# A change to a kernel

A Trainium2 kernel in raw Bass. Each change is traced through the code before it is run; then its result is given, and at the end why.

## The inputs

From the reference program:

~~~python
D_MODEL = 1024
BATCH = 1
SEQ = 128
DEPTH = 2
DEC_BATCH = 1
DEC_SEQ = 256
PAST_LEN = 128
GRID_W = 64
BLOCK = 128
ROPE_BASE = 10000.0
EPS = 1e-6
NEG_INF = -1e30
N_MOD = 6
POOL_WINDOWS = (2, 4, 8, 16)
POOL_GROUPS = 4
POOL_GROUP_DIM = 128
POOL_WIDTH = POOL_GROUPS * POOL_GROUP_DIM
SWA_HEADS = 8
SWA_KV_HEADS = 2
SWA_GROUP = SWA_HEADS // SWA_KV_HEADS
SWA_HEAD_DIM = 64
SWA_WINDOW = 128
MLA_HEADS = 8
MLA_Q_RANK = 384
MLA_KV_RANK = 256
MLA_NOPE_DIM = 64
MLA_ROPE_DIM = 32
MLA_QK_DIM = MLA_NOPE_DIM + MLA_ROPE_DIM
MLA_V_DIM = 64
N_BRANCHES = 3
BRANCH_A_WIDTH = POOL_WIDTH
BRANCH_B_WIDTH = SWA_HEADS * SWA_HEAD_DIM
BRANCH_C_WIDTH = MLA_HEADS * MLA_V_DIM
IN_WIDTHS = (POOL_WIDTH, SWA_HEADS * SWA_HEAD_DIM, SWA_KV_HEADS * SWA_HEAD_DIM,
             SWA_KV_HEADS * SWA_HEAD_DIM, MLA_Q_RANK, MLA_KV_RANK, MLA_ROPE_DIM,
             N_BRANCHES * D_MODEL)
IN_WIDTH = sum(IN_WIDTHS)
N_EXPERTS = 16
EXPERT_HIDDEN = 1024
CAPACITY_FACTOR = 2
~~~

The reference program's inputs, by name, type and shape:

~~~text
x_prompt: float32 [1, 128, 1024]
x_sample: float32 [1, 256, 1024]
cache_swa_k: float32 [1, 2, 128, 2, 64]
cache_swa_v: float32 [1, 2, 128, 2, 64]
cache_mla_ckv: float32 [1, 2, 128, 256]
cache_mla_krope: float32 [1, 2, 128, 32]
c: float32 [1, 1024]
c_ctx: float32 [1024]
w_mod: float32 [2, 1024, 6144]
b_mod: float32 [2, 6144]
norm1_g: float32 [2, 1024]
norm2_g: float32 [2, 1024]
w_in: float32 [2, 1024, 5024]
pool_w: float32 [2, 4, 128, 128]
pool_scale: float32 [2, 512]
swa_q_g: float32 [2, 64]
swa_k_g: float32 [2, 64]
sink: float32 [2, 8]
mla_q_norm_g: float32 [2, 384]
w_q_b: float32 [2, 384, 768]
mla_kv_norm_g: float32 [2, 256]
w_kv_b: float32 [2, 256, 1024]
mla_q_g: float32 [2, 96]
mla_k_g: float32 [2, 96]
w_br_a: float32 [2, 512, 1024]
w_br_b: float32 [2, 512, 1024]
w_br_c: float32 [2, 512, 1024]
w_out: float32 [2, 1024, 1024]
w_router: float32 [2, 1024, 16]
w_gate: float32 [2, 16, 1024, 1024]
w_up: float32 [2, 16, 1024, 1024]
w_down: float32 [2, 16, 1024, 1024]
~~~

## The kernel

This version passes the check below. Parts that the changes do not touch are left out, as marked.

~~~python
from contextlib import ExitStack
import numpy as np
import concourse.bass as bass
from concourse import mybir
F32 = mybir.dt.float32
ALU = mybir.AluOpType
ACT = mybir.ActivationFunctionType
AX = mybir.AxisListType.X
P = 128
D = 1024
KB = D // P
L = 2
T = 3
TOK = T * P
EPS = 1e-6
SH, SD = 8, 64
MH, MQ, NOPE, ROPE, MV = 8, 96, 64, 32, 64
# ... lines 18 to 22 left out
NP = NE // 2
NM = (SH + MH) // 2
UNIT = 2048
RING = 8
RINGX = 16
EARLY = (8, 10, 12)
DOUBLES = EARLY + (0, 2, 4, 6) + (14,)
# ... lines 30 to 36 stand in the diff
          ("slotno", 2 * SLOTS), ("band", 2 * P), ("ropes", 2 * 2 * SD), ("ropem", 2 * 2 * ROPE)]
CONST = {}
_at = 0
# ... lines 40 to 83 left out
            out[g, t0:t0 + n] = 1.0 / (np.clip(t + w // 2, 0, n) - np.clip(t - w // 2, 0, n))
    return out.reshape(1, 4 * TOK)
FRONT, BACK = tuple(range(KB // 2)), tuple(range(KB // 2, KB))
# ... lines 87 to 100 stand in the diff
            use(("seg", s, t), 3 * s + t)
    for k, i in enumerate((1, 3)):
        use(("mod", i), 6 + k)
# ... lines 104 to 108 left out
    use(("mod", 6), 1)
# ... lines 110 to 115 left out
    use(("mod", 7), 7)
# ... lines 117 to 121 left out
    for i in (8, 9):
        use(("mod", i), (7, 0)[i % 2])
# ... lines 124 to 144 left out
    for i in (4, 5):
        use(("mod", i), i - 1)
# ... lines 147 to 153 left out
    for name, b in ((("wo", 0, 1), 5), (("wo", 1, 1), 6), (("wo", 0, 2), 7), (("xt", 1, 0), 0), (("xt", 1, 1), 1),
                    (("wo", 1, 2), 5), (("rpart", 1), 2), (("wo", 0, 0), 6), (("xt", 2, 0), 0), (("xt", 2, 1), 1),
                    (("route", 1), 3), (("rpart", 2), 2), (("wo", 1, 0), 7), (("route", 2), 3), (("xt", 0, 0), 5),
                    (("afft", 0), 4), (("mod", 10), 6), (("xt", 0, 1), 5), (("mod", 11), 7), (("rpart", 0), 4),
                    (("route", 0), 6), (("slt", 0), 5), (("afft", 1), 6), (("slt", 1), 7), (("modb", 10, 0), 5),
                    (("modb", 11, 0), 4)):
        use(name, b)
    count, where = [0] * 8, {}
    for name, bank in uses:
# ... lines 163 to 169 stand in the diff
GROUP = [3, 3, 3, 3, 10, 2, 2, 8]
NG = NP // 2
BANKS = [m + NG * k for m, k in zip(MIXED, GROUP)]
def plan_units():
    units = []
    for i in (0, 2):
        units += [("mod", i, 0), ("mod", i, 1)]
    units += [("seg", 0, 0)]
    for i in (1, 3):
        units += [("mod", i, 0), ("mod", i, 1)]
# ... lines 180 to 182 left out
    for i in (6, 7):
        units += [("mod", i, 0), ("mod", i, 1)]
    units += [("wq", 0, 0), ("wq", 1, 0)]
    for i in (8, 9):
        units += [("mod", i, 0), ("mod", i, 1)]
    units += [("wkv", 0, 0)]
    for b in range(3):
        if b == 2:
            for i in (4, 5):
                units += [("mod", i, 0), ("mod", i, 1)]
# ... lines 193 to 223 left out
def hybrid_step(nc, a, outs):
    with ExitStack() as ctx:
        def sb(name, shape):
            return ctx.enter_context(nc.sbuf_tensor(name, shape, F32))
        def sem(name):
            return ctx.enter_context(nc.semaphore(name))
        x = sb("x", [P, T, D])
        hT = sb("hT", [P, KB, TOK])
        xn = sb("xn", [P, T, D])
# ... lines 233 to 249 left out
        rstd = sb("rstd", [P, 98])
# ... lines 251 to 305 left out
        selT = view(17536, TOK)
        hidT = view(17920, KB, P)
        osb = view(18944, D)
# ... lines 309 to 317 left out
        bank = [ctx.enter_context(nc.psum_tensor(f"bank{b}", [P, 512], F32)) for b in range(8)]
# ... lines 319 to 334 left out
        bank_full = [sem(f"bank_full{b}") for b in range(8)]
        bank_read = [sem(f"bank_read{b}") for b in range(8)]
        landed = [sem(f"landed{s}") for s in range(RINGX)]
        first_half_used = sem("first_half_used")
        x_in = sem("x_in")
# ... lines 340 to 342 left out
        out_done = sem("out_done")
# ... lines 344 to 350 left out
        xss_ready = sem("xss_ready")
        var_ready = sem("var_ready")
        rstd_ready = sem("rstd_ready")
        xn_ready = sem("xn_ready")
# ... lines 355 to 380 left out
        gsel_ready = sem("gsel_ready")
        vsel_ready = sem("vsel_ready")
        xcur_ready = sem("xcur_ready")
# ... lines 384 to 390 stand in the diff
            e.wait_ge(bank_full[b], n + 1)
            return bank[b]
        def wait_read(e, l, name):
            b, n = turn(l, name)
            e.wait_ge(bank_read[b], n + 1)
        def read(l, name, ins):
            b, _ = turn(l, name)
            ins.then_inc(bank_read[b], 1)
        def in_pair(l, b, gr, c, k):
            return l * BANKS[b] + MIXED[b] + gr * GROUP[b] + c * PAIR[b] + k
        def for_groups(e, body):
# ... lines 402 to 407 stand in the diff
        def steps(e, s):
            count = [0]
            def step(ins):
# ... lines 411 to 419 left out
        def row_of(i):
            return g2slot[:, (i - 8) * 512:(i - 7) * 512] if i in (8, 9) else modrow[:, MODROW[i], :]
# ... lines 422 to 424 left out
        def _(sp):
            sp.dma_start(cond, a["condT"]).then_inc(const_in, 16)
            sp.dma_start(const[:, :], a["const"]).then_inc(const_in, 16)
            sp.dma_start(cols[:, :, :], a["cols"]).then_inc(const_in, 16)
            sp.dma_start(x[:, 0, :], a["x_prompt"][0]).then_inc(x_in, 16)
            sp.dma_start(x[:, 1:3, :], a["x_sample"][0].rearrange("(t p) d -> p t d", p=P)).then_inc(x_in, 16)
            def wait_pair(l, gr, c, j):
                g, h = j // 2, j % 2
                if h == 0:
                    sp.wait_ge(first_half_used, l * HALVES + len(FIRSTS) + 6 * (2 * gr + c) + g + 1)
                else:
                    b = (0, 1, 2, 3, 5, 6)[g]
                    sp.wait_ge(bank_full[b], in_pair(l, b, gr, c, PROJECT[b]) + 1)
            def wait_mixing(l, u):
                if u in FIRST_AT:
                    sp.wait_ge(first_half_used, l * HALVES + FIRST_AT[u] + 1)
                else:
                    wait_full(sp, l, last_group(u))
# ... lines 443 to 447 left out
            def load_early(l):
                wait_full(sp, l, ("o", NM - 1))
                for j in range(len(EARLY)):
                    load_double(l, 0, j)
            def load_group(l, gr, first):
                for j in range(len(EARLY) if first else 0, 24):
# ... lines 454 to 458 left out
                    elif s >= RING:
                        sp.wait_ge(x_mixed, 3 * (l + 1))
                        sp.wait_ge(xss_ready, 6 * (l + 1))
# ... lines 462 to 466 left out
            for l in range(L):
                for n, u in enumerate(UNITS):
# ... lines 469 to 471 left out
                    elif l > 0:
                        wait_pair(l - 1, NG - 1, 1, 12 - ND + DOUBLES.index(s - s % 2))
                    width = unit_width(u)
                    sp.dma_start(ring[:, s, 0:width], a["w_mix"][l, n, :, 0:width]).then_inc(landed[s], 16)
                    if n == AFTER_ATTENTION:
                        load_early(l)
# ... lines 478 to 487 stand in the diff
            step = steps(pool, pool_step)
            step(nc.gpsimd.memset(mhalf[:, :], -0.5))
            nc.gpsimd.memset(wrout[:, :, :], 0.0).then_inc(pads_zero, 1)
            events = [0]
            def power(c0, n):
                events[0] += 1
                pool.wait_ge(var_ready, events[0])
                nc.gpsimd.tensor_tensor(rstd[:, c0:c0 + n], var[:, c0:c0 + n], mhalf[:, 0:n], ALU.pow)\
                    .then_inc(rstd_ready, 1)
            for l in range(L):
                if l == 0:
                    pool.wait_ge(pads_zero, 1)
                else:
                    x_final(pool, l - 1)
                loads = [
# ... lines 503 to 506 left out
                    (kT[:, TOK:512], a["ctx_kT"][l]),
                    (vtok[:, 3, :], a["ctx_v"][l]),
                    (ckvT[:, :, TOK:512], a["ctx_ckvT"][l].rearrange("(k p) t -> p k t", p=P)),
# ... lines 510 to 516 stand in the diff
                    pool.dma_start(dst, src).then_inc(layer_in, 16)
                for lo, hi in ((0, 8), (136, 152), (408, 416)):
                    step(nc.gpsimd.memset(upad[:, :, lo:hi], 0.0))
                for t in range(T):
                    power(3 + 8 * t, 8)
                for t in range(T):
                    power(27 + 4 * t, 4)
                pool.wait_ge(layer_in, 16 * NLOAD * (l + 1))
                for g in range(4):
                    wait_read(pool, l, ("u", g))
                    src, w = upad[:, g, :], 1
                    for k in range(g + 1):
                        dst = win[:, k % 2, :]
# ... lines 530 to 532 left out
                        step(nc.gpsimd.tensor_tensor(dst[:, lo:hi], src[:, lo - back:hi - back],
                                                     src[:, lo + ahead:hi + ahead], ALU.add))
                        src, w = dst, 2 * w
# ... lines 536 to 541 left out
                for t in range(T):
                    power(39 + 8 * t, 8)
# ... lines 544 to 546 left out
                pool.dma_start(gb, a["b_mod"][l, 2 * D:3 * D].partition_broadcast(P)).then_inc(gate_row_in, 16)
                pool.dma_start(g2slot[:, :], a["b_mod"][l, 5 * D:6 * D].partition_broadcast(P)).then_inc(gate_row_in, 16)
# ... lines 549 to 558 left out
                pool.wait_ge(gsel_ready, 3 * (l * NG + 1))
                values(0, 0)
                pool.wait_ge(bank_full[BANK_Y], in_pair(l, BANK_Y, 0, 0, 0) + 1)
                values(0, 1)
                with pool.Fori(1, NG) as gr:
                    pool.wait_ge(gsel_ready, 3 * (l * NG + gr + 1))
                    pool.wait_ge(bank_full[BANK_Y], in_pair(l, BANK_Y, gr - 1, 1, 0) + 1)
                    values(gr, 0)
                    pool.wait_ge(bank_full[BANK_Y], in_pair(l, BANK_Y, gr, 0, 0) + 1)
                    values(gr, 1)
        @block.scalar
        def _(act):
# ... lines 571 to 573 left out
            F(cs[:, :, :], cond, ACT.Tanh, scale=0.5).then_inc(cond_tanh, 1)
            sq = [0]
            def square(src, c0, n, more):
# ... lines 577 to 579 left out
                dst = sqb[:, b, c0:c0 + n]
                if len(src.shape) == 3:
                    dst = dst.rearrange("p (h d) -> p h d", d=src.shape[2])
                ins = F(dst, src, ACT.Square)
                if more:
                    step(ins)
                else:
                    ins.then_inc(sq_ready, 1)
# ... lines 588 to 593 stand in the diff
                    xs[0] += 1
            xs = [0]
            def mod_row(l, i):
                ps = wait_full(act, l, ("mod", i))
                read(l, ("mod", i), F(row_of(i), ps[:, :], ACT.Copy))
            def h_evac(l, name, kb):
                k = 0
                ps = wait_full(act, l, (name, kb))
                step(F(hT[:, kb, 0:P], ps[:, 0:P], ACT.Identity, scale=amp[k][:, kb, 0:1], bias=shift[k][:, kb, 0:1]))
                read(l, (name, kb), F(hT[:, kb, P:TOK], ps[:, P:TOK], ACT.Identity, scale=amp[k][:, kb, 1:2],
                                      bias=shift[k][:, kb, 1:2]))
            def h_raw(l, kb):
                ps = wait_full(act, l, ("h1", kb))
                ins = F(hT[:, kb, :], ps[:, 0:TOK], ACT.Copy)
                read(l, ("h1", kb), ins)
                wait_read(act, l, ("h1", kb))
            def h_scale(l, kb):
                for k, (lo, hi) in enumerate(((0, P), (P, TOK))):
                    F(hT[:, kb, lo:hi], hT[:, kb, lo:hi], ACT.Identity, scale=amp[0][:, kb, k:k + 1],
                      bias=shift[0][:, kb, k:k + 1]).then_inc(back_ready, 1)
            def exps(l, m, j):
                scale = SD ** -0.5 if m < SH // 2 else MQ ** -0.5
                act.wait_ge(negm_ready, 16 * l + 2 * m + j + 1)
                sa, _ = turn(l, ("sa", m, j))
                sbk, _ = turn(l, ("sb", m, j))
                step(F(prob[:, j, 0:P], bank[sa][:, 0:P], ACT.Exp, bias=negm[:, j, 0:1], scale=scale,
                       accum_out=rsum[:, j, 0:1]))
                read(l, ("sa", m, j), F(prob[:, j, P:512], bank[sa][:, P:512], ACT.Exp, bias=negm[:, j, 1:2], scale=scale,
# ... lines 622 to 625 left out
                read(l, ("sb", m, j), F(prob[:, j, 512:896], bank[sbk][:, 0:TOK], ACT.Exp, bias=negm[:, j, 2:3],
                                        scale=scale, accum_out=rsum[:, j, 2:3]))
            def gate_tanh(l, b, j):
                ps = wait_full(act, l, ("gate", b, j))
                if 8 * b + j >= 2:
# ... lines 631 to 648 stand in the diff
                for kb in BACK[1::2]:
                    h_scale(l, kb)
                for t in range(T):
# ... lines 652 to 658 left out
                for t in range(T):
                    ps = wait_full(act, l, ("seg", 2, t))
                    step(F(qctok[:, t, 256:QR], ps[:, 0:P], ACT.Copy))
                    c0 = 27 + 4 * t
                    act.wait_ge(cseg_read, 3 * l + t + 1)
                    step(F(yaT[:, 0, 0:QR], qctok[:, t, :], ACT.Square, accum_out=ss[:, c0 + 2:c0 + 3]))
                    step(F(yaT[:, 1, 0:KVR], ps[:, P:QR], ACT.Square, accum_out=ss[:, c0 + 3:c0 + 4]))
# ... lines 666 to 669 left out
                for g in range(4):
                    ps = wait_full(act, l, ("u", g))
                    step(F(upad[:, g, 8:8 + P], ps[:, 0:P], ACT.Copy))
                    read(l, ("u", g), F(upad[:, g, 152:408], ps[:, P:TOK], ACT.Copy))
                mod_row(l, 6)
                for dst, src, s in ((outs[2][0, l], ktok[:, 0, :], ktok_ready), (outs[3][0, l], vtok[:, 0, :], None),
                                    (outs[4][0, l], ckvtok[:, 0, :], ckvtok_ready), (outs[5][0, l], kr[:, 0, :], None)):
                    if s is not None:
                        act.wait_ge(s, 3 * l + 1)
                    act.dma_start(dst, src).then_inc(cache_out, 16)
# ... lines 680 to 741 left out
                def square_x(t):
                    act.wait_ge(x_mixed, 3 * l + TURN[t] + 1)
                    act.wait_ge(xss_ready, xs[0])
                    F(junk, x[:, t, :], ACT.Square, accum_out=ss[:, 95 + t:96 + t]).then_inc(xss_ready, 1)
# ... lines 746 to 756 left out
                def normal_x(t):
                    act.wait_ge(rstd_ready, NPOW * (l + 1) - T + TURN[t] + 1)
                    F(xn[:, t, :], x[:, t, :], ACT.Copy, scale=rstd[:, 95 + t:96 + t]).then_inc(xn2_ready, 1)
# ... lines 760 to 778 left out
                def gathered(gr):
                    for b in (0, 2):
                        act.wait_ge(bank_full[b], in_pair(l, b, gr, 0, 0) + 1)
                        for i in range(2):
# ... lines 783 to 786 left out
                            F(xcur[:, kb, :, CP:USED], v[:, :, CP:USED], ACT.Identity, scale=amp[k][:, kb, 1:2],
                              bias=shift[k][:, kb, 1:2]).then_inc(xcur_ready if i == 0 else bank_read[b], 1)
                def group_step(gr, more):
                    for c in range(2):
                        for h in range(2):
                            b = BANK_G[h]
                            act.wait_ge(bank_full[b], in_pair(l, b, gr, c, PROJECT[b]) + 1)
                            F(th[:, h, :], bank[b][:, :], ACT.Tanh, scale=0.5).then_inc(th_ready, 1)
                        for h in range(2):
                            act.wait_ge(bank_full[BANK_T], in_pair(l, BANK_T, gr, c, h) + 1)
                            F(hidT[:, 4 * h:4 * h + 4, :], bank[BANK_T][:, :].rearrange("p (b t) -> p b t", t=P), ACT.Copy)\
                                .then_inc(bank_read[BANK_T], 1)
                        act.wait_ge(bank_full[BANK_Y], in_pair(l, BANK_Y, gr, c, 0) + 1)
                        F(selT, bank[BANK_Y][:, 0:TOK], ACT.Copy).then_inc(bank_read[BANK_Y], 1)
# ... lines 801 to 806 left out
        def _(dve):
# ... lines 808 to 811 left out
            def variance(c0, n, width, last=True):
                ins = V.tensor_scalar(var[:, c0:c0 + n], ss[:, c0:c0 + n], 1.0 / width, EPS, ALU.mult, ALU.add)
                if last:
                    ins.then_inc(var_ready, 1)
                else:
                    step(ins)
            def wait_rstd():
                ev[0] += 1
                dve.wait_ge(rstd_ready, ev[0])
            def reduce_squares(h, d, c0):
                dve.wait_ge(sq_ready, sq[0] + 1)
                V.reduce_sum(ss[:, c0:c0 + h], sqb[:, sq[0] % 2, 0:h * d].rearrange("p (h d) -> p h d", d=d), axis=AX)\
# ... lines 824 to 826 left out
            def rotate(v, heads, width, table, last):
# ... lines 828 to 836 left out
                    o5 = rb.rearrange("p h (x y f) -> p h x y f", y=2, f=q)[:, :, :, half, :]
                    s5 = sin[:, :, half, :].unsqueeze(1).to_broadcast([P, heads, 2, q])
                    step(V.tensor_tensor(o5, v5, s5, ALU.mult))
# ... lines 840 to 849 stand in the diff
                v = ps[:, 0:4 * n].rearrange("p (b s) -> p b s", s=2)
                b0, g0 = COL_B + 24 * k, (COL_N1, COL_N2)[k]
                def col(c):
                    return cols[:, l, c + lo:c + hi].unsqueeze(2).to_broadcast([P, n, 2])
                step(V.tensor_tensor(shift[k][:, lo:hi, :], v[:, 0:n, :], col(b0), ALU.add))
                b, c = turn(l, ("modcol", name))
                V.tensor_tensor(amp[k][:, lo:hi, :], v[:, n:2 * n, :], col(b0 + KB), ALU.add).then_inc(bank_read[b], 1)
                dve.wait_ge(bank_read[b], c + 1)
                step(V.tensor_scalar(amp[k][:, lo:hi, :], amp[k][:, lo:hi, :], 1.0, None, ALU.add))
                V.tensor_tensor(amp[k][:, lo:hi, :], amp[k][:, lo:hi, :], col(g0), ALU.mult).then_inc(cols_ready, 1)
                dve.wait_ge(cols_ready, 3 * l + count)
            def h_raw(l, kb):
                ps = wait_full(dve, l, ("h1", kb))
                read(l, ("h1", kb), V.tensor_copy(hT[:, kb, :], ps[:, 0:TOK]))
                wait_read(dve, l, ("h1", kb))
            def h_scale(l, kb):
                for k, (lo, hi) in enumerate(((0, P), (P, TOK))):
                    V.tensor_scalar(hT[:, kb, lo:hi], hT[:, kb, lo:hi], amp[0][:, kb, k:k + 1], shift[0][:, kb, k:k + 1],
                                    ALU.mult, ALU.add).then_inc(back_ready, 1)
            def h_evac(l, name, kb):
                k = 0
                ps = wait_full(dve, l, (name, kb))
                step(V.tensor_scalar(hT[:, kb, 0:P], ps[:, 0:P], amp[k][:, kb, 0:1], shift[k][:, kb, 0:1], ALU.mult, ALU.add))
                read(l, (name, kb), V.tensor_scalar(hT[:, kb, P:TOK], ps[:, P:TOK], amp[k][:, kb, 1:2], shift[k][:, kb, 1:2],
                                                    ALU.mult, ALU.add))
            def merge(l, b, j):
                ps = wait_full(dve, l, ("br", b, j))
                wait_read(dve, l, ("gate", b, j))
                dst = merged[:, j, :] if b == 0 else gated
                V.scalar_tensor_tensor(dst, tanh_g[:, j % 2, :], 1.0, ps[:, 0:TOK], ALU.add, ALU.mult)\
                    .then_inc(bank_read[turn(l, ("br", b, j))[0]], 1)
                wait_read(dve, l, ("br", b, j))
                if b:
                    V.tensor_tensor(merged[:, j, :], merged[:, j, :], gated, ALU.add).then_inc(merged_ready, 1)
# ... lines 884 to 886 left out
            def maxima(l, m, j):
                sa, sbk = wait_full(dve, l, ("sa", m, j)), wait_full(dve, l, ("sb", m, j))
                if m < SH // 2:
                    step(V.tensor_tensor(sa[:, 256:TOK], sa[:, 256:TOK], band[:, 0, :], ALU.add))
                    step(V.tensor_tensor(sbk[:, 0:P], sbk[:, 0:P], band[:, 1, :], ALU.add))
# ... lines 892 to 900 left out
            def divide(l, m, j):
                wait_read(dve, l, ("sb", m, j))
                den = rsum[:, j, :]
                if m < SH // 2:
                    dve.wait_ge(sink_ready, SH * l + 2 * m + j + 1)
                    step(V.tensor_tensor(esink[:, j, :], esink[:, j, :], rsum[:, j, :], ALU.add))
# ... lines 907 to 909 left out
                    V.tensor_scalar(prob[:, j, lo:hi], prob[:, j, lo:hi], rinv[:, j, n:n + 1], None, ALU.mult)\
                        .then_inc(prob_ready, 1)
            dve.wait_ge(cond_tanh, 1)
# ... lines 913 to 927 stand in the diff
                dve.wait_ge(layer_in, 16 * NLOAD * (l + 1))
                step(V.tensor_scalar(negsink[:, :], rows[:, ROW_SINK:NROW], -1.0, None, ALU.mult))
                def row(c, heads, width):
                    return rows[:, c:c + width].unsqueeze(1).to_broadcast([P, heads, width])
                for t in range(T):
                    reduce_squares(SH, SD, 3 + 8 * t)
                    variance(3 + 8 * t, 8, SD)
                for t in range(T):
                    wait_rstd()
                    q = qtok[:, t, :].rearrange("p (h d) -> p h d", d=SD)
                    b, n = turn(l, ("seg", 0, t))
                    V.tensor_tensor(qtok[:, t, :].rearrange("p (b j d) -> p j b d", j=2, d=SD),
                                    bank[b][:, :].rearrange("p (j b d) -> p j b d", j=2, d=SD),
                                    rstd[:, 3 + 8 * t:11 + 8 * t].rearrange("p (j b) -> p j b", j=2).unsqueeze(3)
                                    .to_broadcast([P, 2, 4, SD]), ALU.mult)\
                        .then_inc(bank_read[b], 1)
                    dve.wait_ge(bank_read[b], n + 1)
# ... lines 945 to 950 left out
                for t in range(T):
                    c0 = 27 + 4 * t
                    reduce_squares(2, SD, c0)
                    dve.wait_ge(dseg_read, 4 * l + t + 1)
                    variance(c0, 2, SD, False)
                    variance(c0 + 2, 1, QR, False)
                    variance(c0 + 3, 1, KVR)
                for t in range(T):
                    c0 = 27 + 4 * t
# ... lines 960 to 963 left out
                    V.tensor_tensor(k, bank[b][:, 0:P].rearrange("p (h d) -> p h d", d=SD),
                                    rstd[:, c0:c0 + 2].unsqueeze(2).to_broadcast([P, 2, SD]), ALU.mult)\
                        .then_inc(bank_read[b], 1)
                    dve.wait_ge(bank_read[b], n + 1)
# ... lines 968 to 979 left out
                    dve.sem_inc(bank_read[b], 1)
# ... lines 981 to 987 left out
                def key_stats(t):
                    c0 = 63 + 8 * t
# ... lines 990 to 992 left out
                def query(t):
                    c0 = 39 + 8 * t
# ... lines 995 to 998 left out
                    for h in range(2):
                        b, n = turn(l, ("wq", h, t))
                        V.tensor_tensor(v[:, 4 * h:4 * h + 4, :], bank[b][:, 0:QR].rearrange("p (h d) -> p h d", d=MQ),
                                        rstd[:, c0 + 4 * h:c0 + 4 * h + 4].unsqueeze(2).to_broadcast([P, 4, MQ]),
                                        ALU.mult).then_inc(bank_read[b], 1)
                        dve.wait_ge(bank_read[b], n + 1)
# ... lines 1005 to 1010 left out
                def key(t):
                    c0 = 63 + 8 * t
# ... lines 1013 to 1015 left out
                    for h in range(2):
                        b, n = turn(l, ("wkv", t, h))
                        dve.wait_ge(v_read, 8 * l + 2 * t + h + 1)
                        V.tensor_tensor(v[:, 4 * h:4 * h + 4, 0:NOPE],
                                        bank[b][:, :].rearrange("p (h c) -> p h c", c=P)[:, :, 0:NOPE],
                                        rstd[:, c0 + 4 * h:c0 + 4 * h + 4].unsqueeze(2).to_broadcast([P, 4, NOPE]),
                                        ALU.mult).then_inc(bank_read[b], 1)
                        dve.wait_ge(bank_read[b], n + 1)
# ... lines 1024 to 1062 left out
                for j in range(KB):
                    merge(l, 2, j)
                    if j < 2:
                        i, c = 4 + j, j * 512
                        for v in range(2):
                            ps = wait_full(dve, l, ("modb", i, v))
                            V.tensor_tensor(g1b[:, v, c:c + 512], ps[:, :], gb[:, c:c + 512], ALU.add)\
                                .then_inc(bank_read[turn(l, ("modb", i, v))[0]], 1)
# ... lines 1071 to 1075 left out
                def add_mixed(n, t):
                    ps = wait_full(dve, l, ("wo", n, t))
                    V.tensor_tensor(wtmp[:, n, :], ps[:, :], g1b[:, min(t, 1), n * 512:(n + 1) * 512], ALU.mult)\
                        .then_inc(bank_read[turn(l, ("wo", n, t))[0]], 1)
                    wait_read(dve, l, ("wo", n, t))
                    xs = x[:, t, n * 512:(n + 1) * 512]
# ... lines 1082 to 1087 left out
                def x_variance(t):
                    dve.wait_ge(xss_ready, 6 * l + 4 + TURN[t])
# ... lines 1090 to 1094 left out
                def logits(t):
# ... lines 1096 to 1098 left out
                    V.scalar_tensor_tensor(logit[:, t, :], ps[:, 0:NE], rstd[:, 95 + t:96 + t], rcon[:, min(t, 1), :],
                                           ALU.mult, ALU.add).then_inc(bank_read[b], 1)
                    dve.wait_ge(bank_read[b], n + 1)
# ... lines 1102 to 1162 left out
                for i in (10, 11):
                    ps = wait_full(dve, l, ("modb", i, 0))
                    c = (i - 10) * 512
                    V.tensor_tensor(g2slot[:, c:c + 512], ps[:, :], g2slot[:, c:c + 512], ALU.add)\
                        .then_inc(bank_read[turn(l, ("modb", i, 0))[0]], 1)
                k = 1
                def gathered(gr):
                    for b in (1, 3):
                        dve.wait_ge(bank_full[b], in_pair(l, b, gr, 0, 0) + 1)
                        for i in range(2):
                            kb = 2 * b + i
                            v = bank[b][:, i * 256:(i + 1) * 256].rearrange("p (e s) -> p e s", s=SLOTS)
                            V.tensor_scalar(xcur[:, kb, :, 0:CP], v[:, :, 0:CP], amp[k][:, kb, 0:1], shift[k][:, kb, 0:1],
                                            ALU.mult, ALU.add).then_inc(xcur_ready, 1)
# ... lines 1177 to 1183 stand in the diff
                        b = BANK_G[h]
                        V.scalar_tensor_tensor(th[:, h, :], th[:, h, :], 1.0, bank[b][:, :], ALU.add, ALU.mult)\
                            .then_inc(bank_read[b], 1)
                        dve.wait_ge(bank_read[b], in_pair(l, b, gr, c, PROJECT[b]) + 1)
                        b = BANK_U[h]
                        dve.wait_ge(bank_full[b], in_pair(l, b, gr, c, PROJECT[b]) + 1)
                        V.scalar_tensor_tensor(th[:, h, :], th[:, h, :], 0.5, bank[b][:, :], ALU.mult, ALU.mult)\
# ... lines 1191 to 1215 stand in the diff
        @block.tensor
        def _(pe):
            mm = nc.tensor.matmul
            turn_over = nc.tensor.transpose
            def begin(l, name):
                b, n = turn(l, name)
                if n:
                    pe.wait_ge(bank_read[b], n)
                return bank[b]
            def done(l, name, ins):
                ins.then_inc(bank_full[turn(l, name)[0]], 1)
# ... lines 1227 to 1230 left out
            def mod(l, i, halves=(0, 1)):
                ps = begin(l, ("mod", i)) if 0 in halves else bank[turn(l, ("mod", i))[0]]
                for h in halves:
                    arrived(l, ("mod", i, h))
                    w = unit_view(("mod", i, h))
                    for q in range(4):
                        ins = mm(ps[32 * q:32 * q + 32, :], cs[:, 4 * h + q, :], w[:, q, :], start=(h == 0), stop=(h == 1))
                    if h == 0:
                        ins.then_inc(first_half_used, 1)
                    else:
                        done(l, ("mod", i), ins)
            def mod_cols(l, k, i, j, last):
                wait_read(pe, l, ("mod", i))
                ps = bank[turn(l, ("modcol", k))[0]]
                for c in range(4):
                    ins = mm(ps[:, 8 * j + 2 * c:8 * j + 2 * c + 2], row_of(i)[:, c * P:(c + 1) * P], pair,
                             start=True, stop=True)
# ... lines 1248 to 1259 stand in the diff
                    if m < SH // 2:
                        return qT[SD * j:SD * j + SD, m, :], kT[SD * j:SD * j + SD, :]
                    return qmT[0:MQ, 2 * (m - 4) + j, :], kmT[0:MQ, 2 * (m - 4) + j, :]
                for j in range(2):
                    q, k = operands(j)
                    mm(both[j][0][:, 0:P], q[:, 0:P], k[:, 0:P], start=True, stop=True)
                for j in range(2):
                    q, k = operands(j)
                    done(l, ("sa", m, j), mm(both[j][0][:, P:512], q[:, P:2 * P], k[:, P:512], start=True, stop=True))
                for j in range(2):
                    q, k = operands(j)
                    done(l, ("sb", m, j), mm(both[j][1][:, 0:TOK], q[:, 2 * P:TOK], k[:, P:512], start=True, stop=True))
            def gate(l, b, j):
                ps = begin(l, ("gate", b, j))
                for h in range(2):
# ... lines 1275 to 1277 left out
                    for q in range(4):
                        ins = mm(ps[:, 0:TOK], w[:, q, (j % 4) * P:(j % 4 + 1) * P], hT[:, 4 * h + q, :],
# ... lines 1280 to 1282 left out
                done(l, ("gate", b, j), ins)
            def branch(l, b, j):
                ps = begin(l, ("br", b, j))
# ... lines 1286 to 1306 left out
            def values(l, m):
# ... lines 1308 to 1313 left out
                for j in range(2):
                    mm(o[SD * j:SD * j + SD, 0:P], v(0, j), probT[:, j, 0, :], start=True, stop=True)
                for t in range(3):
                    for j in range(2):
                        ins = mm(o[SD * j:SD * j + SD, P:TOK], v(1 + t, j),
                                 probT[:, j, 1 + 2 * t:3 + 2 * t, :].rearrange("p a b -> p (a b)"),
                                 start=(t == 0), stop=(t == 2))
                done(l, ("o", m), ins)
            pe.wait_ge(const_in, 48)
            pe.wait_ge(cond_ready, 1)
            for l in range(L):
                def segment(s, h, tiles):
# ... lines 1326 to 1328 left out
                    for t in tiles:
                        ps = begin(l, ("seg", s, t)) if h == 0 else bank[turn(l, ("seg", s, t))[0]]
                        for q in range(4):
                            if s == 0 and t == 0:
                                if h == 0:
                                    wait_read(pe, l, ("h1", q))
                                elif q == 0:
                                    pe.wait_ge(back_ready, 8 * (l + 1))
                            ins = mm(ps[:, 0:n], hT[:, 4 * h + q, t * P:(t + 1) * P], w[:, q, 0:n],
                                     start=(h == 0 and q == 0), stop=(h == 1 and q == 3))
                        if h == 0 and t == 2:
                            ins.then_inc(first_half_used, 1)
# ... lines 1341 to 1353 stand in the diff
                begin(l, ("modcol", 2))
                mod_cols(l, 2, 1, 0, False)
                mod_cols(l, 2, 3, 1, True)
# ... lines 1357 to 1361 left out
                for g in range(4):
                    ps = begin(l, ("u", g))
                    for h in range(2):
                        arrived(l, ("seg", 3, h))
                        w = unit_view(("seg", 3, h))
                        for q in range(4):
                            ins = mm(ps[:, 0:TOK], w[:, q, g * P:(g + 1) * P], hT[:, 4 * h + q, :],
# ... lines 1369 to 1371 left out
                    done(l, ("u", g), ins)
                mod(l, 6)
                for t in range(T):
                    ps = begin(l, ("tq", t))
# ... lines 1376 to 1378 left out
                    done(l, ("tq", t), ins)
                for t in range(T):
                    ps = begin(l, ("tkc", t))
# ... lines 1382 to 1462 left out
                for j in range(KB):
                    gate(l, 2, j)
                    branch(l, 2, j)
                    if j < 2:
                        wait_read(pe, l, ("mod", 4 + j))
# ... lines 1468 to 1518 left out
                def gate_row(i):
                    wait_read(pe, l, ("mod", i))
                    ps = begin(l, ("modb", i, 0))
                    done(l, ("modb", i, 0), mm(ps[:, :], pickslot, modrow[:, i % 2, :], start=True, stop=True))
                def gather_sample(gr, bs):
                    pe.wait_ge(gsel_ready, 3 * (l * NG + gr) + 2)
                    for b in bs:
                        pe.wait_ge(bank_read[b], in_pair(l, b, gr, 0, 0))
# ... lines 1527 to 1533 left out
                def gather_prompt(gr):
                    pe.wait_ge(gsel_ready, 3 * (l * NG + gr + 1))
                    for b in range(4):
# ... lines 1537 to 1541 left out
                        ins.then_inc(bank_full[b], 1)
# ... lines 1543 to 1562 left out
                mod(l, 10)
                turn_x(0, 1)
                mod(l, 11, (0,))
                router(0)
                mod(l, 11, (1,))
# ... lines 1568 to 1572 left out
                turn_slots(1, 0, 1)
                gather_sample(0, (3,))
                pe.wait_ge(xn2_ready, 3 * l + 3)
# ... lines 1576 to 1582 stand in the diff
                        begin_pair(b, PROJECT[b])
                        for h in range(2):
                            j = 12 * c + 2 * g + h
                            s = DOUBLES[j % ND]
                            pe.wait_ge(landed[s], 16 * (l * LANDS[s] + LANDED[s] + gr * (24 // ND) + j // ND + 1))
                            for q in range(4):
                                for e in range(2):
                                    w = expert_slot(s + e)
                                    ins = mm(bank[b][64 * e:64 * e + 64, :], lhs(e, 4 * h + q), w[:, q, :],
# ... lines 1592 to 1594 left out
                        ins.then_inc(bank_full[b], 1)
                    if c == 0:
                        pe.wait_ge(xcur_ready, (l * NG + gr + 1) * 12)
                        for b in range(4):
                            begin_pair(b, 1)
# ... lines 1600 to 1602 left out
                    for h in range(2):
                        begin_pair(BANK_T, h)
                        b = BANK_U[h]
                        pe.wait_ge(bank_read[b], in_pair(l, b, gr, c, PROJECT[b]) + 1)
                        for k in range(4):
                            ins = turn_over(bank[BANK_T][:, k * P:(k + 1) * P], th[:, h, k * P:(k + 1) * P], ident)
                        ins.then_inc(bank_full[BANK_T], 1)
                    begin_pair(BANK_Y, 0)
                    pe.wait_ge(vsel_ready, l * 2 * NP + 2 * (2 * gr + c) + 2)
                    for t in range(T):
                        ins = turn_over(bank[BANK_Y][:, t * P:(t + 1) * P], vsel[:, t, :], ident)
                    ins.then_inc(bank_full[BANK_Y], 1)
                    if more:
# ... lines 1616 to 1634 stand in the diff
def mixing_units(v):
    out = np.zeros((L, NU, P, UNIT), np.float32)
    for n, (kind, i, h) in enumerate(UNITS):
        half = slice(h * 512, (h + 1) * 512)
        if kind == "mod":
            w = v["w_mod"][:, half, i * 512:(i + 1) * 512]
        elif kind == "seg":
            c0, c1 = ((512, 1024), (1024, 1536), (1536, 1952), (0, 512))[i]
            w = np.zeros((L, 512, 512), np.float32)
            w[:, :, 0:c1 - c0] = v["w_in"][:, half, c0:c1]
# ... lines 1645 to 1648 left out
        elif kind == "gate":
            c0 = 1952 + i[0] * D + i[1] * 512
            w = v["w_in"][:, half, c0:c0 + 512]
        elif kind == "br":
            w = v[("w_br_a", "w_br_b", "w_br_c")[i[0]]][:, :, i[1] * 512:(i[1] + 1) * 512]
            if i[0] == 1:
                w = w.reshape(L, 2, 4, SD, 512).transpose(0, 2, 1, 3, 4).reshape(L, 512, 512)
# ... lines 1656 to 1658 left out
        out[:, n, :, 0:k * width] = w.reshape(L, k, P, width).transpose(0, 2, 1, 3).reshape(L, P, k * width)
    return out
def expert_units(v):
    out = np.empty((L, NP, 6, 2, P, 2, 4, 512), np.float32)
# ... lines 1663 to 1666 left out
def kernel(**inputs):
# ... lines 1668 to 1692 left out
    outs = [nc.dram_tensor(f"out_{i}", s, F32, kind="ExternalOutput").ap() for i, s in enumerate(OUTPUTS)]
# ... lines 1694 to 1699 left out
~~~

## The check

Each version is built for the chip and then run in the instruction-level simulator with its race detector on. The run must end, and the outputs must be finite and agree with the reference within bounds. A version can fail by a data race, a semaphore race, a deadlock, NaN or inf, wrong values, a read of memory that it has not written, or a refusal by the build. The simulator fills memory that was never written with NaN and refuses most reads of bytes that still belong to an earlier tile.

## Change 1, to the kernel above

~~~diff
--- before.py
+++ after.py
@@ -30,7 +30,7 @@
 ND = len(DOUBLES)
 NEG = -1e30
 NLOAD = 8
-NPOW = 17
+NPOW = 19
 COL_B, COL_N1, COL_N2, COL_PS, NCOL = 0, 48, 56, 64, 68
 ROW_QG, ROW_KG, ROW_QCG, ROW_KVG, ROW_MQG, ROW_MKG, ROW_SINK, NROW = 0, 64, 128, 512, 768, 864, 960, 968
 _sizes = [("ident", P), ("ones", P), ("pick0", P), ("pick1", P), ("pickslot", P), ("pair", 2), ("fold", NE),
@@ -87,14 +87,14 @@
 MODROW = {0: 0, 2: 1, 1: 0, 3: 1, 6: 0, 7: 1, 4: 0, 5: 1, 10: 0, 11: 1}
 TILES = (1, 2, 0)
 TURN = {t: n for n, t in enumerate(TILES)}
-def plan_banks():
+def plan_banks(l):
     uses = []
     def use(name, bank):
         uses.append((name, bank))
     for k, i in enumerate((0, 2)):
         use(("mod", i), k)
     use(("modcol", 0), 2)
-    for kb in BACK + FRONT:
+    for kb in (FRONT + BACK if l else BACK + FRONT):
         use(("h1", kb), 4 + kb % 4)
     for s in range(2):
         for t in range(T):
@@ -163,7 +163,8 @@
         where[name] = (bank, count[bank])
         count[bank] += 1
     return where, count
-WHERE, MIXED = plan_banks()
+WHERE, MIXED = zip(*(plan_banks(l) for l in range(L)))
+MIXED = MIXED[0]
 BANK_G, BANK_U, BANK_D, BANK_T, BANK_Y = (0, 2), (1, 3), (5, 6), 4, 7
 PROJECT = {0: 1, 1: 1, 2: 1, 3: 1, 5: 0, 6: 0}
 PAIR = [1, 1, 1, 1, 5, 1, 1, 4]
@@ -384,7 +385,7 @@
         th_ready = sem("th_ready")
         block = ctx.enter_context(nc.Block())
         def turn(l, name):
-            b, n = WHERE[name]
+            b, n = WHERE[l][name]
             return b, l * BANKS[b] + n
         def wait_full(e, l, name):
             b, n = turn(l, name)
@@ -402,6 +403,10 @@
             with e.Fori(0, NG - 1) as gr:
                 body(gr, True)
             body(NG - 1, False)
+        def x_added(e, l, n, t):
+            i = 3 * n + t
+            b = (BANK_Y, BANK_T)[i % 2]
+            e.wait_ge(bank_read[b], in_pair(l, b, NG - 1, 1, i // 2 + (2 if b == BANK_T else 1)) + 1)
         def x_final(e, l):
             for b in (BANK_T, BANK_Y):
                 e.wait_ge(bank_read[b], (l + 1) * BANKS[b])
@@ -478,10 +483,12 @@
                 load_group(l, 0, True)
                 with sp.Fori(1, NG) as gr:
                     load_group(l, gr, False)
-            x_final(sp, L - 1)
-            sp.dma_start(outs[0][0], x[:, 0, :]).then_inc(out_done, 16)
-            sp.dma_start(outs[1][0].rearrange("(t p) d -> p t d", p=P), x[:, 1:3, :]).then_inc(out_done, 16)
-            sp.wait_ge(out_done, 32)
+            for n in range(2):
+                for t in range(T):
+                    x_added(sp, L - 1, n, t)
+                    dst = outs[0][0] if t == 0 else outs[1][0, (t - 1) * P:t * P]
+                    sp.dma_start(dst[:, n * 512:(n + 1) * 512], x[:, t, n * 512:(n + 1) * 512]).then_inc(out_done, 16)
+            sp.wait_ge(out_done, 96)
             sp.wait_ge(cache_out, 64 * L)
         @block.gpsimd
         def _(pool):
@@ -510,7 +517,8 @@
                     (kr[:, 3, :], a["ctx_kr"][l]),
                 ]
                 assert len(loads) == NLOAD
-                power(0, 3)
+                for t in range(T):
+                    power(t, 1)
                 if l == 0:
                     pool.wait_ge(landed[slot_of(UNITS[5])], 16)
                 for dst, src in loads:
@@ -588,6 +596,10 @@
                     sq[0] += 1
             def x_stats(l, c0):
                 for t in range(T):
+                    if l == 0:
+                        act.wait_ge(x_in, 32)
+                    else:
+                        x_added(act, l - 1, 1, t)
                     if xs[0]:
                         act.wait_ge(xss_ready, xs[0])
                     F(junk, x[:, t, :], ACT.Square, accum_out=ss[:, c0 + t:c0 + t + 1]).then_inc(xss_ready, 1)
@@ -631,18 +643,18 @@
                     act.wait_ge(merged_ready, 24 * l + 8 * b + j - 1)
                 read(l, ("gate", b, j), F(tanh_g[:, j % 2, :], ps[:, 0:TOK], ACT.Tanh, scale=0.5))
             for l in range(L):
+                x_stats(l, 0)
                 if l == 0:
-                    act.wait_ge(x_in, 32)
-                else:
-                    x_final(act, l - 1)
-                x_stats(l, 0)
-                mod_row(l, 0)
-                for kb in BACK[1::2]:
-                    h_raw(l, kb)
-                mod_row(l, 2)
+                    mod_row(l, 0)
+                    for kb in BACK[1::2]:
+                        h_raw(l, kb)
+                    mod_row(l, 2)
                 act.wait_ge(cols_ready, 3 * l + 1)
                 for kb in FRONT[1::2]:
                     h_evac(l, "h1", kb)
+                if l > 0:
+                    for kb in BACK[1::2]:
+                        h_raw(l, kb)
                 for i in (1, 3):
                     mod_row(l, i)
                 act.wait_ge(cols_ready, 3 * l + 2)
@@ -840,10 +852,12 @@
                 last(V.tensor_tensor(v, ra, rb, ALU.add))
             def heads_norm(v, src, r0, heads, width):
                 step(V.tensor_tensor(v, src, rstd[:, r0:r0 + heads].unsqueeze(2).to_broadcast([P, heads, width]), ALU.mult))
-            def normalise(l, c0):
-                for t in range(T):
-                    V.tensor_scalar(xn[:, t, :], x[:, t, :], rstd[:, c0 + t:c0 + t + 1], None, ALU.mult)\
-                        .then_inc(xn_ready, 1)
+            def normalise(t):
+                wait_rstd()
+                V.tensor_scalar(xn[:, t, :], x[:, t, :], rstd[:, t:t + 1], None, ALU.mult).then_inc(xn_ready, 1)
+            def mod_row(l, i):
+                ps = wait_full(dve, l, ("mod", i))
+                read(l, ("mod", i), V.tensor_copy(row_of(i), ps[:, :]))
             def mod_cols(l, k, name, lo, hi, count):
                 ps = wait_full(dve, l, ("modcol", name))
                 n = hi - lo
@@ -913,15 +927,28 @@
             step(V.scalar_tensor_tensor(cs[:, :, :], cs[:, :, :], 1.0, cond, ALU.add, ALU.mult))
             V.tensor_scalar(cs[:, :, :], cs[:, :, :], 0.5, None, ALU.mult).then_inc(cond_ready, 1)
             for l in range(L):
-                dve.wait_ge(xss_ready, 6 * l + 3)
-                variance(0, 3, D)
-                wait_rstd()
-                normalise(l, 0)
-                for kb in BACK[0::2]:
-                    h_raw(l, kb)
+                def first_variance(t):
+                    dve.wait_ge(xss_ready, 6 * l + t + 1)
+                    variance(t, 1, D)
+                if l > 0:
+                    mod_row(l, 0)
+                first_variance(0)
+                first_variance(1)
+                normalise(0)
+                if l > 0:
+                    mod_row(l, 2)
+                first_variance(2)
+                normalise(1)
+                normalise(2)
+                if l == 0:
+                    for kb in BACK[0::2]:
+                        h_raw(l, kb)
                 mod_cols(l, 0, 0, 0, KB // 2, 1)
                 for kb in FRONT[0::2]:
                     h_evac(l, "h1", kb)
+                if l > 0:
+                    for kb in BACK[0::2]:
+                        h_raw(l, kb)
                 mod_cols(l, 0, 2, KB // 2, KB, 2)
                 for kb in BACK[0::2]:
                     h_scale(l, kb)
@@ -1177,7 +1204,7 @@
                             V.tensor_scalar(xcur[:, kb, :, CP:USED], v[:, :, CP:USED], amp[k][:, kb, 1:2],
                                             shift[k][:, kb, 1:2], ALU.mult, ALU.add)\
                                 .then_inc(xcur_ready if i == 0 else bank_read[b], 1)
-                def pair_step(gr, c, more):
+                def pair_step(gr, c, more, last=False):
                     for h in range(2):
                         n = l * 2 * NP + 4 * gr + 2 * c + h
                         dve.wait_ge(th_ready, n + 1)
@@ -1191,25 +1218,33 @@
                             .then_inc(bank_read[b], 1)
                     if more:
                         gathered(gr + 1)
-                    for n in range(2):
+                    def scale(n):
                         b = BANK_D[n]
                         dve.wait_ge(bank_full[b], in_pair(l, b, gr, c, 0) + 1)
                         V.tensor_tensor(osb[:, n * 512:(n + 1) * 512], bank[b][:, :], g2slot[:, n * 512:(n + 1) * 512],
                                         ALU.mult).then_inc(bank_read[b], 1)
-                    for s in range(6):
-                        n, t = s // 3, s % 3
-                        b = (BANK_Y, BANK_T)[s % 2]
-                        i = in_pair(l, b, gr, c, s // 2 + (2 if b == BANK_T else 1)) + 1
-                        dve.wait_ge(bank_full[b], i)
-                        xs = x[:, t, n * 512:(n + 1) * 512]
-                        V.tensor_tensor(xs, xs, bank[b][:, :], ALU.add).then_inc(bank_read[b], 1)
-                        dve.wait_ge(bank_read[b], i)
+                    def add(n):
+                        for t in range(T):
+                            s = 3 * n + t
+                            b = (BANK_Y, BANK_T)[s % 2]
+                            i = in_pair(l, b, gr, c, s // 2 + (2 if b == BANK_T else 1)) + 1
+                            dve.wait_ge(bank_full[b], i)
+                            xs = x[:, t, n * 512:(n + 1) * 512]
+                            V.tensor_tensor(xs, xs, bank[b][:, :], ALU.add).then_inc(bank_read[b], 1)
+                            dve.wait_ge(bank_read[b], i)
+                    scale(0)
+                    if last:
+                        add(0)
+                    scale(1)
+                    if not last:
+                        add(0)
+                    add(1)
                 def group_step(gr, more):
                     pair_step(gr, 0, False)
                     if more:
                         dve.wait_ge(vsel_ready, l * 2 * NP + 4 * gr + 4)
                         chosen(gr + 1, TILES)
-                    pair_step(gr, 1, more)
+                    pair_step(gr, 1, more, not more)
                 dve.wait_ge(xpad_zero, l + 1)
                 gathered(0)
                 for_groups(dve, group_step)
@@ -1248,12 +1283,13 @@
                 if last:
                     done(l, ("modcol", k), ins)
             def norm_turn(l, name, k, kbs):
-                pe.wait_ge(xn_ready, 3 * l + 3)
-                for kb in kbs:
-                    ps = begin(l, (name, kb))
-                    for t in range(T):
+                for t in range(T):
+                    pe.wait_ge(xn_ready, 3 * l + t + 1)
+                    for kb in kbs:
+                        ps = begin(l, (name, kb)) if t == 0 else bank[turn(l, (name, kb))[0]]
                         ins = turn_over(ps[:, t * P:(t + 1) * P], xn[:, t, kb * P:(kb + 1) * P], ident)
-                    done(l, (name, kb), ins)
+                        if t == T - 1:
+                            done(l, (name, kb), ins)
             def scores(l, m):
                 both = [(begin(l, ("sa", m, j)), begin(l, ("sb", m, j))) for j in range(2)]
                 def operands(j):
@@ -1341,13 +1377,16 @@
                         if h == 1:
                             done(l, ("seg", s, t), ins)
                 mod(l, 0)
-                norm_turn(l, "h1", 0, BACK)
+                if l == 0:
+                    norm_turn(l, "h1", 0, BACK)
                 mod(l, 2)
                 begin(l, ("modcol", 0))
                 mod_cols(l, 0, 0, 0, False)
                 mod_cols(l, 0, 2, 1, True)
                 norm_turn(l, "h1", 0, FRONT)
                 segment(0, 0, range(T))
+                if l > 0:
+                    norm_turn(l, "h1", 0, BACK)
                 mod(l, 1)
                 mod(l, 3)
                 segment(1, 0, (0,))
@@ -1576,7 +1615,7 @@
                 gather_prompt(0)
                 gate_row(10)
                 gate_row(11)
-                def pair_step(gr, c, more):
+                def pair_step(gr, c, more, last=False):
                     def begin_pair(b, k):
                         pe.wait_ge(bank_read[b], in_pair(l, b, gr, c, k))
                     def project(g, b, lhs):
@@ -1616,19 +1655,26 @@
                         gather_sample(gr + 1, range(4))
                         gather_prompt(gr + 1)
                     begin_pair(BANK_T, 2)
-                    for n in range(2):
+                    def project_down(n):
                         project(4 + n, BANK_D[n], lambda e, kb: hidT[:, kb, 64 * e:64 * e + 64])
-                    for s in range(6):
-                        n, t = s // 3, s % 3
-                        if t == 0:
-                            pe.wait_ge(bank_read[BANK_D[n]], in_pair(l, BANK_D[n], gr, c, 0) + 1)
-                        b = (BANK_Y, BANK_T)[s % 2]
-                        begin_pair(b, s // 2 + (2 if b == BANK_T else 1))
-                        mm(bank[b][:, :], selT[:, t * P:(t + 1) * P], osb[:, n * 512:(n + 1) * 512],
-                           start=True, stop=True).then_inc(bank_full[b], 1)
+                    def combine(n):
+                        pe.wait_ge(bank_read[BANK_D[n]], in_pair(l, BANK_D[n], gr, c, 0) + 1)
+                        for t in range(T):
+                            s = 3 * n + t
+                            b = (BANK_Y, BANK_T)[s % 2]
+                            begin_pair(b, s // 2 + (2 if b == BANK_T else 1))
+                            mm(bank[b][:, :], selT[:, t * P:(t + 1) * P], osb[:, n * 512:(n + 1) * 512],
+                               start=True, stop=True).then_inc(bank_full[b], 1)
+                    project_down(0)
+                    if last:
+                        combine(0)
+                    project_down(1)
+                    if not last:
+                        combine(0)
+                    combine(1)
                 def group_step(gr, more):
                     pair_step(gr, 0, False)
-                    pair_step(gr, 1, more)
+                    pair_step(gr, 1, more, not more)
                 for_groups(pe, group_step)
 INPUTS = ["x_prompt", "x_sample", "b_mod", "pool_w", "w_router"]
 OUTPUTS = [(1, P, D), (1, 2 * P, D), (1, L, P, P), (1, L, P, P), (1, L, P, KVR), (1, L, P, ROPE)]
~~~

### Trace

1. The hunks, in order.
- `NPOW` goes from 17 to 19.
- `plan_banks(l)` gives h1 the order FRONT+BACK for l=1. `WHERE` becomes a tuple of dicts, and `MIXED` keeps layer 0's counts.
- `turn` indexes `WHERE[l]`.
- `x_added` is a new wait on bank_read[7] or bank_read[4].
- SP writes the outputs as six half-row DMAs, and out_done is awaited at 96.
- Pool runs `power(t, 1)` three times.
- `x_stats` waits per tile.
- ACT drops `x_final` everywhere and mod rows 0 and 2 in layer 1, where BACK `h_raw` moves later.
- DVE gains `normalise(t)`, `mod_row` and a new start-of-layer order.
- The DVE and PE `pair_step` interleave the halves when `last`.
- PE `norm_turn` has t outermost, and BACK moves behind segment(0,0) in layer 1.

2. Do the power counts agree? Before, one `power(0, 3)` per layer; now three, so 17+2 = 19. `normal_x` waits `NPOW * (l + 1) - T + TURN[t] + 1`, which still names the last three powers of a layer. DVE increments var_ready once per `variance(t, 1, D)`. Its order in a layer is var0, var1, norm0, var2, norm1, norm2, and `wait_rstd` counts ev 1, 2, 3 in layer 0, matching Pool's powers t=0,1,2. When var1 is written Pool may be reading var column 0, but the columns differ. norm0 awaits rstd_ready 1 and reads column 0. Only DVE raises var_ready and only Pool raises rstd_ready, so no other increment can stand in. `mhalf[:, 0:1]` and `var[:, t:t+1]` are ordinary SBUF operands.

3. Is `x_added` naming the right reads? DVE `add` uses s=3n+t, bank Y(7) for even s, T(4) for odd, index s//2+1 or s//2+2. By hand: s=0: bank 7, k=1. s=1: bank 4, k=2. s=2: bank 7, k=2. s=3: bank 4, k=3. s=4: bank 7, k=3. s=5: bank 4, k=4. `PAIR` gives bank 4 five turns and bank 7 four, so k=4 and k=3 are the last. `x_added` computes the same k, at group NG-1, c=1, plus 1. Earlier halves are covered because DVE executes `dve.wait_ge(bank_read[b], i)` after each add, so the s=3 increment comes after s=0, 1 and 2 have finished. Hence ACT reading all of x[:, 0, :] after s=3 sees both halves final.

4. With `x_final(act, l-1)` gone, does ACT's first square of layer 1 touch something still in use? It writes `junk`, whose definition is left out. At that point PE may still read selT and osb[512:1024] for s=4 and s=5. Printed evidence on its place: SP, before filling slots with `s >= RING` beyond the early ones, waits `xss_ready, 6 * (l + 1)`, the count after all squares of the layer. That suggests `junk` shares bytes with ring slots from 8 up. In the last pair PE's order is project_down(0), combine(0), project_down(1), combine(1). s=3 belongs to combine(1), and the Trainium skill's TensorE page states that matmuls complete in program order, so every expert-weight read is over by then. The overlap in that place is ordered. The exact offset of `junk` is not printed, and this is the least certain spot. By t=2 ACT has waited for bank 7's last and bank 4's last read, which together equal `x_final`.

5. Does DVE's `mod_row` in layer 1 race over modrow? It writes modrow[:,0,:] and modrow[:,1,:]. The last readers in layer 0 are PE `gate_row(10)` and `gate_row(11)`; DVE waited `wait_full(dve, l, ("modb", i, 0))` for both. ACT's next writes are mod rows 1 and 3, after `act.wait_ge(cols_ready, 3 * l + 1)`. DVE raises that after the PE column matmuls that read rows 0 and 2. PE waits `wait_read(pe, l, ("mod", i))`, raised by DVE now. In layer 0 ACT still does it, so each row has exactly one reader. The DVE PSUM source with an SBUF output is legal.

6. Do the bank turns agree with the new order? Layer 1: bank 4 holds h1 0 then 4, bank 5 holds 1 then 5, bank 6 holds 2, 6, then mod 1, bank 7 holds 3, 7, then mod 3. PE issues FRONT, segment(0,0) on banks 0 to 2, BACK, mod 1, mod 3: same sequence per bank. modcol 0 on bank 2 precedes seg(0,2) as planned. Counts per bank are independent of l, so `MIXED[0]` serves both. Each bank's h1 tiles are read by one engine: 0,2,4,6 by DVE and 1,3,5,7 by ACT.

7. Does `norm_turn` lose a wait? `begin` runs at t==0 for each kb, and `done` sits on the t=2 transpose. xn_ready is 3l+1, 3l+2, 3l+3, raised by DVE in tile order. No engine reads the bank before `done`. The transposes write disjoint columns and add nothing. DVE rewriting xn in layer 1 comes after its adds, which rest on gathers earlier in PE's order.

8. Can layer 1's start deadlock? PE: mod 0, mod 2, columns, FRONT, segment, BACK, mod 1. DVE: row 0, var0, var1, norm0, row 2, var2, norm1, norm2, mod_cols, FRONT 0 and 2, BACK 4 and 6, mod_cols 2. ACT: three squares, cols_ready, FRONT 1 and 3, BACK 5 and 7, rows 1 and 3. Row 2 needs only PE mod 2, which precedes PE's wait on row 0. FRONT needs norm0 to norm2, none of which needs FRONT. Segment h=0 waits on h1 0 to 3, all before any BACK read. Pool's `x_final` needs only finished adds. Layer 0 keeps its old order. The units are consumed in the same order, so SP's first_half_used counts stand.

9. Is the last pair consistent across engines? PE combine(0) waits bank 5's read, raised by DVE scale(0); s=2 on bank 7 waits the read of s=0, raised by add(0). DVE then waits bank 6, filled by project_down(1), which PE reaches after combine(0). scale(1) writes osb[512:], while combine(0) reads osb[:512]. `last` is `not more`, true only in the final peeled group on both engines. A middle pair keeps the old order: two projections, then both combines.

10. SP outputs: each DMA reads a finished 512-column half while DVE may add to the other half, so the bytes are disjoint. Six times 16 is 96, and the only wait is for the total, so in-flight DMAs sharing out_done do no harm. Destination `outs[1][0, (t - 1) * P:t * P]` gives rows 0-127 and 128-255, shapes [128,512].

11. x_stats counts: xss_ready rises by three at the layer's start, and `first_variance` waits 6l+t+1, agreeing with six per layer and with `x_variance` at 6l+4+TURN. hT BACK writes in layer 1 run beside PE reads of FRONT blocks only, and segment h=1 still waits back_ready 8(l+1).

12. Weighing: no count, order or operand failed. The riskiest new access is ACT's early write of `junk` in layer 1, closed as far as printed by `act.wait_ge` through `x_added` plus PE's in-order completion. Should its bytes lie under osb or selT instead, a data race would come first. The forecast is a pass.

Verdict before the run: it passes the check (chance of passing: 84 in 100).

### Result

The version passed the check. It also gave the right result on a Trainium2 chip.

## Why change 1 passed

A near version failed with a semaphore race:

~~~text
SemaphoreRace: Activation (I-1189) waits for semaphore $133 x_in >= 16, which can be met by SP (I-55) (incremented it to 16) and also by SP (I-56) (incremented it to 32): on hardware the wait may pass after either.
~~~

From that version to this one:

~~~diff
--- before.py
+++ after.py
@@ -598,5 +598,5 @@
                 for t in range(T):
                     if l == 0:
-                        act.wait_ge(x_in, 16 if t == 0 else 32)
+                        act.wait_ge(x_in, 32)
                     else:
                         x_added(act, l - 1, 1, t)
~~~

The easiest place to break is the first read of `x` in layer 0. `x_in` is raised by two loads from SP: `x[:, 0, :]` and `x[:, 1:3, :]`, each `.then_inc(x_in, 16)`. Hunk 8 moves the wait into the per-tile loop of `x_stats`, which invites a wait for tile 0's load alone. The version keeps `act.wait_ge(x_in, 32)` for every t. 32 = 16 + 16 is the total of both DMAs, so only one set of increments can meet it, and all three tiles have then landed.

The near version differs only there: `16 if t == 0 else 32`. Its message names `x_in >= 16`, which SP I-55 or I-56 can meet. The rule comes from the message and from the Trainium skill's DMA page: completion is not FIFO per issuing engine, and when two DMAs in flight share a semaphore, an intermediate count does not say which bytes have landed. A stale square of tile 0 is what that wait would allow; not run on a chip.

In layer 1 the per-tile wait is safe because the `bank_read` turns that `x_added` awaits are raised by DVE adds, and DVE waits after each add. ACT's increments of the same semaphores (`hidT`, `selT`) belong to earlier turns, and PE's `begin_pair` refills a bank only after the read before it. SP's six output DMAs share `out_done` likewise, and only the total 96 is awaited.

The trace in hindsight. The forecast was right. Step 3 closes the layer 1 wait: i = 3, 4, 5 give banks 4, 7, 4 with k = 3, 3, 4, as the DVE adds do. Step 10 applies the deciding rule to `out_done` (6 × 16 = 96), yet no step examines `x_in`, whose two 16s and wait at 32 are where the near version fell. Step 11 counts only `xss_ready`. The counts recomputed for steps 2, 3, 6 and 9 agree. In step 8, 'Layer 0 keeps its old order' is too wide: the rows and h1 blocks keep it, but `first_variance`, `normalise(t)` and the tile-outermost `norm_turn` change layer 0 as well; no wait there is circular, so the forecast stands. Step 4 rests on left-out lines for where `junk` lies; the run met no race there in the simulator, and the one chip run gave the right result. Step 7 also leans partly on unprinted gather lines.

To carry over. When a wait for several DMA loads is split per tile, check how many DMAs raise that semaphore: if two in flight share it, only their full total may be awaited, unless each load gets its own semaphore.
